# A change to a kernel

A Trainium2 kernel in raw Bass. Each change is traced through the code before it is run; then its result is given, and at the end why.

## The inputs

From the reference program:

~~~python
D_MODEL = 1024
BATCH = 1
SEQ = 512
DEPTH = 2
GLA_HEADS = 4
GLA_DK = 64
GLA_DV = 128
GLA_GATE_RANK = 16
GLA_GATE_TEMP = 16.0
GLA_CHUNK = 64
NSA_HEADS = 8
NSA_KV_GROUPS = 2
NSA_HPG = NSA_HEADS // NSA_KV_GROUPS
NSA_DH = 64
NSA_CMP_BLOCK = 32
NSA_CMP_STRIDE = 16
NSA_CMP_HIDDEN = 128
NSA_SEL_BLOCK = 64
NSA_TOPN = 16
NSA_WINDOW = 512
NSA_QBLOCK = 128
NSA_BRANCHES = 3
SGU_WIDTH = 2 * D_MODEL
SGU_GROUPS = 8
SGU_CHUNK = 128
FFN_HIDDEN = 4 * D_MODEL
NORM_EPS = 1e-6
NEG_BIG = -1e30
POS_BIG = 1e30
EVEN_PROJ_SIZES = (GLA_HEADS * GLA_DK, GLA_HEADS * GLA_DK, GLA_HEADS * GLA_DV, GLA_GATE_RANK, GLA_HEADS * GLA_DV, NSA_HEADS * NSA_DH, NSA_KV_GROUPS * NSA_DH, NSA_KV_GROUPS * NSA_DH, NSA_KV_GROUPS * NSA_DH, NSA_KV_GROUPS * NSA_DH, NSA_KV_GROUPS * NSA_DH, NSA_KV_GROUPS * NSA_DH, NSA_HEADS * NSA_BRANCHES)
EVEN_PROJ_WIDTH = sum(EVEN_PROJ_SIZES)
EVEN_MIX_WIDTH = GLA_HEADS * GLA_DV + NSA_HEADS * NSA_DH
DEPTH_2 = 1
HEAD_DIM = 64
N_HEADS_B = 4
def setup_inputs(seed=0):
    out = dict(first_inputs(seed))
    for name, value in second_inputs(seed + 1).items():
        if name != "x":
            out[name + "_2"] = value
    return out
def setup_inputs(seed=0):
    import zlib
    import numpy as np
    out = dict(_drawn_inputs(seed))
    spreads = {}
    factors = {'nsa_gate_b': 4.701,
     'o_ln_g': 3.8,
     'o_ln_b': 8.0,
     'b_ada_2': 6.216,
     'norm_mix_2': 8.0,
     'norm_ffn_2': 8.0,
     'norm_final_2': 2.781}
    for name, (base, spread) in spreads.items():
        noise = np.random.default_rng([zlib.crc32(name.encode()), seed]).standard_normal(out[name].shape)
        drawn = base * np.exp(spread * noise) if base else spread * noise
        out[name] = jnp.asarray(drawn.astype(out[name].dtype))
    for name, factor in factors.items():
        out[name] = (out[name] * factor).astype(out[name].dtype)
    return out
~~~

## The kernel

This version passes the check below. Parts that the changes do not touch are left out, as marked.

~~~python
from contextlib import ExitStack
import numpy as np
import concourse.bass as bass
from concourse import mybir
F32 = mybir.dt.float32
F32R = mybir.dt.float32r
I32 = mybir.dt.int32
ALU = mybir.AluOpType
ACT = mybir.ActivationFunctionType
AX = mybir.AxisListType
P = 128
SEQ, D = 512, 1024
NT = SEQ // P
# ... lines 14 to 17 left out
HD = 64
# ... lines 19 to 64 left out
def program(nc, A, out):
# ... lines 66 to 81 left out
    with ctx:
# ... lines 83 to 86 left out
        def place(name, shape, at_kb, dt=F32):
            stack = ExitStack()
            if at_kb:
                arena[0] += 1
                stack.enter_context(nc.sbuf_tensor(f"pad{arena[0]}", [P, int(at_kb * KB_)], F32))
            t = stack.enter_context(nc.sbuf_tensor(name, shape, dt))
            stack.close()
            return t
# ... lines 95 to 101 left out
        key_parts = place("key_parts", [P, 4, SEQ], 0, F32R)
        g1_row = sb("g1_row", [P, D])
# ... lines 104 to 129 left out
        W_, M_, R_, E_, X_, Y_ = 0, 4, 20, 24, 34, 66
        work = place("work", [P, 2, SEQ], W_)
        const_rows = place("const_rows", [P, 3, P], W_)
        m = place("m", [P, NT, D], M_)
        row_gain = place("row_gain", [P, D], R_)
        x_hi = place("x_hi", [P, DK, SEQ], X_, F32R)
        x_lo = place("x_lo", [P, DK, SEQ], X_ + 16, F32R)
        h2_hi = place("h2_hi", [P, 12, SEQ], Y_, F32R)
        h2_lo = place("h2_lo", [P, 12, SEQ], Y_ + 24, F32R)
        ada_w = place("ada_w", [P, 2, 1024], Y_ + 48)
        ada_acc = place("ada_acc", [P, 2, 1024], E_)
        e_t = place("e_t", [P, 8, SEQ], Y_)
        nq_s = place("nq_s", [P, 8, SEQ], Y_ + 16, F32R)
        key_parts_y = place("key_parts_y", [P, 2, SEQ], Y_ + 32, F32R)
        x_c = place("x_c", [P, 4, SEQ], Y_ + 36)
        o_gla = place("o_gla", [P, 4, SEQ], Y_ + 36)
        g_v = place("g_v", [P, NT, 512], Y_ + 44)
        v_sw = place("v_sw", [P, NT, 4, HD], Y_ + 52)
        k_end = place("k_end", [P, 2, SEQ], Y_ + 56.25)
        k_end_t = place("k_end_t", [P, 2, P], Y_ + 60.25)
        gla_mask = place("gla_mask", [P, P], Y_ + 61.25)
        key_part_k = place("key_part_k", [P, SEQ], Y_ + 60.25, F32R)
        cmp_one = place("cmp_one", [P, NT, 32], Y_ + 61.75)
        cmp_hid = place("cmp_hid", [P, 4, 32], Y_ + 62.25)
        k_cmp = place("k_cmp", [P, 2, 32], Y_ + 62.75)
        cmp_add = place("cmp_add", [P, NT, 32], Y_ + 63)
        cmp_x = [place("cmp_x_k", [P, 2, 8, 2, CMP_N], W_), place("cmp_x_v", [P, 2, 8, 2, CMP_N], M_)]
        cmp_rows = place("cmp_rows", [P, P], M_ + 4)
        v_cmp = place("v_cmp", [P, NT, 2, HD], W_)
        gn_sum = place("gn_sum", [P, SEQ], W_ + 2)
        key_hi = [[key_parts[:, 0, :], key_parts[:, 1, :]], [key_parts[:, 2, :], key_parts[:, 3, :]]]
        key_lo = [[key_parts_y[:, 0, :], key_parts_y[:, 1, :]], [key_part_f[:, :], key_part_k[:, :]]]
        cmp_w1 = [place("cmp_w1_k", [P, 16, P], E_), place("cmp_w1_v", [P, 16, P], Y_ + 8)]
        am = place("am", [P, 2, 2, P], E_ + 8)
        cum = place("cum", [P, 2, SEQ], M_)
        t1 = place("t1", [P, 2, SEQ], M_ + 4)
        state = place("state", [P, 2, 8, P], M_ + 8)
        gn_square = place("gn_square", [P, 4, SEQ], M_ + 8)
        cmp_p = place("cmp_p", [P, 8, NT, 32], M_)
        cmp_pt = place("cmp_pt", [P, 8, P], M_ + 4)
        w_gate = place("w_gate", [P, 256], R_)
        gate_rows = place("gate_rows", [P, NG_COLS], R_ + 1)
        cmp_w2 = place("cmp_w2", [P, 2, HD], R_ + 1.5)
        keep = place("keep", [P, SEQ], R_ + 2)
# ... lines 174 to 180 stand in the diff
        gla_lo = place("gla_lo", [P, 4, SEQ], X_ + 16, F32R)
        u_t = place("u_t", [P, 8, SEQ], M_)
        v_ln = place("v_ln", [P, NT, SGU], Y_ + 32)
        y_hi = place("y_hi", [P, 16, SEQ], Y_, F32R)
        y_lo = place("y_lo", [P, NT, SGU], Y_ + 32, F32R)
        w_s = place("w_s", [P, 8, P], E_)
        w_sum = place("w_sum", [P, 8, P], E_)
        w_st = place("w_st", [P, 8, P], E_ + 4)
        bn = place("bn", [P, NT, 4, 6], E_ + 8)
        mv = place("mv", [P, NT, 2], E_ + 8.75)
        b_s_row = place("b_s_row", [P, 8, P], R_)
        small_row = place("small_row", [P, P], E_ + 9)
        q_k = place("q_k", [P, 12, SEQ], Y_)
        gate_t = place("gate_t", [P, 2 * DK, SEQ], Y_)
        bias_near = place("bias_near", [P, SLOTS, 256], Y_ + 24)
        bias_far = place("bias_far", [P, 2, SLOTS, 224], Y_ + 28)
        q_kb = place("q_kb", [P, 4, SEQ], Y_ + 36)
        f_tmp = place("f_tmp", [P, SEQ], Y_ + 44)
        f_cols = place("f_cols", [P, NT, 4], Y_ + 44)
        o_rows = place("o_rows", [P, 2, P], Y_ + 46)
        f_pick = place("f_pick", [P, 4], Y_ + 47, F32R)
        v_ab = place("v_ab", [P, NT, 1024], M_)
        causal_row = place("causal_row", [P, SEQ], W_)
        f_two = place("f_two", [P, SEQ], W_ + 2, F32R)
        s_prob = place("s_prob", [P, 2, SEQ], E_)
        s_prob_t = place("s_prob_t", [P, 2, SEQ], R_)
        yt_hi = place("yt_hi", [P, 4, SEQ], Y_ + 48, F32R)
        yt_lo = place("yt_lo", [P, 4, SEQ], Y_ + 56, F32R)
        mg_hi = place("mg_hi", [P, DK, SEQ], X_, F32R)
        mg_lo = place("mg_lo", [P, DK, SEQ], X_ + 16, F32R)
        col_no = place("col_no", [P, 260], Y_ + 48, I32)
        col_f = place("col_f", [P, 260], Y_ + 50)
        dist = place("dist", [P, 2, 256], Y_ + 52)
        dist_i = place("dist_i", [P, 256], Y_ + 54, I32)
        bad = place("bad", [P, 3, 256], Y_ + 55)
        head_at = {1: (Y_ + 8, Y_ + 28, Y_ + 16, Y_ + 36), 2: (Y_, Y_ + 24, Y_ + 16, Y_ + 40),
                   3: (Y_, Y_ + 8, Y_ + 16, E_), 4: (Y_, Y_ + 24, Y_ + 16, Y_ + 40),
                   5: (Y_ + 8, Y_ + 28, Y_ + 16, Y_ + 36)}
        head_hi, head_lo = [{(p, i): place(f"head_{kind}{p}{i}", [P, TILE], at[2 * i + (kind == "lo")], F32R)
                             for p, at in head_at.items() for i in range(2)} for kind in ("hi", "lo")]
        ps = ctx.enter_context(nc.psum_tensor("ps", [P, 8, 512], F32))
# ... lines 222 to 251 left out
        n_scored, n_maxed, n_exped, n_scaled, n_turned, n_copied, n_valued, n_taken = (sem(x) for x in (
            "n_scored", "n_maxed", "n_exped", "n_scaled", "n_turned", "n_copied", "n_valued", "n_taken"))
# ... lines 254 to 280 left out
        w_g1, w_g2 = rows(A["w_ffn_in_2"][0]), rows(A["w_ffn_out_2"][0])
        def by8(t, s):
            return t[:, s, :].rearrange("p (k c) -> p k c", k=8)
        def head_by8(t, p, i):
            return t[p, i][:, :].rearrange("p (k c) -> p k c", k=8)
        def v_b(t):
            return t[:, TILE:2 * TILE + 32].rearrange("p (k c) -> p k c", k=8)
        def by4(t, s):
            return t[:, s, :].rearrange("p (k c) -> p k c", k=4)
        def by2(t, s):
            return t[:, s, :].rearrange("p (k c) -> p k c", k=2)
        PASSES = ["e_out", "f0_down0", "f0_down1", "f0_down2", "o_out", "f1_down0", "f1_down1",
                  "f1_down2", "s_out", "g_down0", "g_down1"]
        def h2_base(name):
            base = {"f0_0": 0, "f0_1": 12, "f0_2": 24, "f1_0": 32, "f1_1": 44, "f1_2": 56, "g_0": 64, "g_1": 76}
            return base[name]
        HALVED = ("e_out", "f0_down2", "o_out", "f1_down2", "s_out", "g_down1")
        def sum_done(pass_no, t):
            st = S[PASSES[pass_no]]
            if PASSES[pass_no] in HALVED:
                return st.done + st.count - 2 + ((1, 2, 3, 5) if pass_no == 10 else (1, 2, 4, 5))[t]
            return st.done + st.count - 1 + t + 1
        HEADS = {1: "f0_up0", 2: "o_u0", 3: "f1_up0", 4: "s_qk", 5: "g_up0"}
        def x_base(p, a):
            return DK + 2 * DK * (p - 1) + DK * a
        def turned_piece(p, a, k):
            bank_ = 4 * a + (S[HEADS[p]].unit + (0, 1, 0, 1, 2, 3, 2, 3)[k]) % 4
            c = (0, 0, 1, 1, 0, 0, 1, 1)[k] * 256
            return ps[:, bank_, c:c + 256]
        mixed_after = {6: (0, 1), 7: (2, 3), 8: (4,), 9: (5, 6), 10: (7, 8), 11: (9,), 12: (10, 11), 13: (12, 13),
                       14: (14,), 15: (15,)}
        m_adds = {2: 0, 3: 2, 6: 4, 7: 6}
        CONTINUED = ("f0_down1", "f0_down2", "f1_down1", "f1_down2", "g_down1")
        GOES_ON = ("f0_down0", "f0_down1", "f1_down0", "f1_down1", "g_down0")
        ada_taken_at = {(0, 1): {1: 0, 4: 1}, (1, 1): {1: 3}, (1, 2): {0: 4}}
        ada_column = {0: 0, 1: 1, 3: 2, 4: 3}
        N_UNITS_E = [(it, t, half) for it in range(4) for t in (3, 1, 2, 0) for half in range(2)]
        N_N = len(N_UNITS_E)
        DENSE_E = 2 * E_IN.index("gr0")
# ... lines 320 to 325 stand in the diff
        def r_during(u):
            return [(x, u - at) for x, at in r_first.items() if at <= u < at + DK]
        def r_finished(u):
            return [x for x, k in r_during(u) if k == DK - 1]
        S_UNITS = [(dil_, it, t, half) for dil_ in (True, False) for it in range(2) for t in range(NT) for half in range(2)]
        N_S = len(S_UNITS)
        class Filler:
            def __init__(self):
                self.units = []
                for name, kind in (("s_qkb", "turned"), ("s_vb", "straight"), ("s_gate", "turned"),
                                   ("s_upa", "up")):
                    st = S[name]
                    for i in range(st.count):
                        for f in range(st.per):
                            self.units.append((name, kind, i, f))
                self.steps = [(j, k) for j in range(len(self.units)) for k in range(self.depth(j))]
                self.first = S["s_qkb"].unit
                before, after = DK, (4, 4)
                n = len(self.steps) - before - sum(after)
                self.bounds = [0, before] + [before + n * (u + 1) // N_S for u in range(N_S)]
                for count in after:
                    self.bounds.append(self.bounds[-1] + count)
            def depth(self, j):
                return {"up": 2, "straight": 4}.get(self.units[j][1], DK)
            def during(self, phase):
                return self.steps[self.bounds[phase]:self.bounds[phase + 1]]
            def fill_of(self, pair):
                return self.during(2 * pair + 1) + self.during(2 * pair + 2)
            def ends(self, pair):
                steps = self.fill_of(pair)
                return [(j, at < len(steps) // 2) for at, (j, k) in enumerate(steps) if k == self.depth(j) - 1]
            def finished(self, phase):
                return [j for j, k in self.during(phase) if k == self.depth(j) - 1]
            def tile(self, j):
                name, kind, i, f = self.units[j]
                return S[name].first + i
            def closes(self, j):
                return j + 1 == len(self.units) or self.tile(j + 1) != self.tile(j)
            def unit(self, j):
# ... lines 365 to 376 left out
        def _(sp):
# ... lines 378 to 388 left out
            def load_listed(name, w, cols):
                for i, c in enumerate(cols):
# ... lines 391 to 408 left out
            def load_e(i):
# ... lines 410 to 416 left out
                elif name in two:
                    load(i, s, [(by8(w_raw, s)[:, :, q * P:(q + 1) * P], w_e[:, :, c:c + P])
                                for q, c in enumerate(two[name])])
# ... lines 420 to 442 left out
            for i, chunk in enumerate(E_OUT):
                n = S["e_out"].first + i
                load(n, n % 2, [(by2(w_raw, n % 2), w_eo[:, 2 * chunk:2 * chunk + 2, :])])
            sp.wait_ge(n_taken, N_N // 2)
# ... lines 447 to 490 left out
        def _(pool):
# ... lines 492 to 520 left out
            nc.gpsimd.memset(v_cmp[:, :, :, :], 0.0).then_inc(e_masks, 1)
# ... lines 522 to 526 left out
            def ada_chunk(cc):
# ... lines 528 to 538 left out
                if cc in (2, 5):
                    row_ = g1_row if cc == 2 else g2_row
# ... lines 541 to 584 left out
        def _(act):
# ... lines 586 to 720 left out
            def take_in(x):
# ... lines 722 to 740 left out
                elif name == "kc":
                    for g in range(2):
                        lo = ps[g * HD:(g + 1) * HD, bank_, :]
                        nc.scalar.activation(x_c[0:HD, 2 * f + g, :], lo, ACT.Copy)
                        o = nc.scalar.activation(x_c[HD:P, 2 * f + g, 0:SEQ - 1], lo[:, 1:SEQ], ACT.Copy)
# ... lines 746 to 759 left out
                else:
                    if f == 0:
                        act.wait_ge(bank_free, 4 + 18)
                    o = nc.scalar.activation(v_sw[:, 2 * f:2 * f + 2, :, :], src.rearrange("p (t x d) -> p t x d", t=2, x=4),
# ... lines 764 to 799 left out
            def cmp_keep(w):
                act.wait_ge(cmp_turned, w + 1)
                nc.scalar.activation(cmp_pt[:, 4 * w:4 * w + 4, :], ps[:, 7, :].rearrange("p (h q) -> p h q", h=4),
# ... lines 803 to 815 left out
            def in_between(x):
# ... lines 817 to 838 left out
                if x == 13:
# ... lines 840 to 842 left out
                    for t in range(NT):
                        r = slice(32 * t, 32 * t + 32)
                        o = nc.scalar.activation(v_cmp[r, t, :, :], ps[r, 7, 192:320].rearrange("p (g c) -> p g c", g=2), ACT.Copy)
                    o.then_inc(cmp_act, 1)
                if x == 14:
                    cmp_copy(0)
                if x == 15:
                    cmp_exp(0)
                if x == 16:
                    keep_o(7)
                    act.wait_ge(gla_oe, 8)
                    for hd in range(GLA_HEADS):
                        o = nc.scalar.activation(gn_square[:, hd, :], o_gla[:, hd, :], ACT.Square)
                    o.then_inc(gn_sq, 1)
                    cmp_exp(1)
                if x == 17:
                    cmp_keep(0)
                if x == 18:
                    cmp_keep(1)
            st = S["e_in"]
            for x in range(DENSE_E):
                if x == 1:
                    split_hi(2, 0, loaded(2), 1)
                elif x % 2 == 0 and 2 < x < 18:
                    n = x // 2 + 1
                    split_hi(n, n % 2, loaded(n), x)
                ahead_of(x)
                if x == 17:
                    split_hi(10, 0, loaded(10), 18)
                take_in(x)
                in_between(x)
            def n_stat(u):
                return att_stat[:, u % 2, :]
            def n_exp(u, z):
                it, t, half = N_UNITS_E[u]
                nk = P * (t + 1)
                act.wait_ge(n_maxed, 2 * u + z + 1)
                if u >= 2:
                    act.wait_ge(n_turned, 2 * (u - 2) + z + 1)
                nc.scalar.activation(n_prob[:, u % 2, z, 0:nk], ps[:, 2 * (u % 2) + z, 0:nk], ACT.Exp, scale=-1.0,
                                     bias=n_stat(u)[:, z:z + 1], accum_out=n_stat(u)[:, 2 + z:3 + z]).then_inc(n_exped, 1)
            def n_copy(u, z):
# ... lines 885 to 893 stand in the diff
            def gla_high(hd):
                act.wait_ge(gla_value, hd + 1)
                nc.scalar.activation(gla_hi[:, hd, :], o_gla[:, hd, :], ACT.Copy).then_inc(gla_hi_ready, 1)
            def split_hi_part(n, part):
                if part == 0:
                    act.wait_ge(w_loaded[n % 2], loaded(n))
                    act.wait_ge(mm_done, 2 * (n - 1))
                c = slice(part * TILE // 2, (part + 1) * TILE // 2)
                o = nc.scalar.activation(w_hi[:, n % 2, c], w_raw[:, n % 2, c], ACT.Copy)
                if part:
                    o.then_inc(w_hi_ready, 1)
            for u in range(2):
                n_exp(u, 0)
                n_exp(u, 1)
            take_r(DENSE_E)
            for u in range(N_N):
                n_copy(u, 0)
                n_copy(u, 1)
                if u + 2 < N_N:
                    n_exp(u + 2, 0)
                    n_exp(u + 2, 1)
                if u:
                    for x in r_finished(u - 1):
                        take_r(x)
                if u in hi_parts:
                    split_hi_part(*hi_parts[u])
            n = len(E_IN) + 1
            split_hi(n, n % 2, loaded(n), 2 * len(E_IN))
# ... lines 922 to 927 stand in the diff
                split_next(S["e_out"], i, i % 2, i // 2)
            post(0, 4, False, 0, 1)
            def mlp_up(l, part):
                st, base = S[f"f{l}_up{part}"], h2_base(f"f{l}_{part}")
                def turn(i, q, it):
                    if part or i > 1:
                        split_next(st, i, q, it)
                    for f in range(2):
                        unit_wait(st, i, f)
                        act.wait_ge(h2_ready, i * 2 + (base + f + 1))
                        nc.scalar.activation(work[:, f, :], ps[:, bank(st, q, f), :], ACT.Relu).then_inc(bank_free, 1)
                if part:
                    tiles(act, st, turn)
                    return
                for i in range(st.count):
                    turn(i, i % 2, i // 2)
            def mlp_layer(l, first_pass, e):
                mlp_up(l, 0)
                splits(f"f{l}_down0")
                copy_sum(first_pass)
                mlp_up(l, 1)
                splits(f"f{l}_down1")
                mlp_up(l, 2)
                splits_halved(f"f{l}_down2")
                if l == 0:
                    act.wait_ge(ada_rows, 1)
                    act.dma_start(w_s[:, :, :], A["o_w_s"][0].rearrange("g t s -> t g s")).then_inc(ws_loaded, 16)
                post(first_pass + 2, e, True, {0: 4, 1: 12}[l], {0: 2, 1: 4}[l])
            act.wait_ge(mod_rows_loaded, 48)
            nc.scalar.activation(c_col[:, :], c_col[:, :], ACT.Silu).then_inc(c_ready, 1)
            mlp_layer(0, 1, 12)
            def gelu_u(st, i, f, j):
                unit_wait(st, i, f)
                if j >= 8:
                    act.wait_ge(y_value, j - 7)
                nc.scalar.activation(u_t[:, j % 8, :], ps[:, (st.unit + 2 * i + f) % 4, :],
                                     ACT.Gelu_apprx_tanh).then_inc(bank_free, 1)
            def y_high(f):
# ... lines 966 to 1175 left out
        def _(dve):
# ... lines 1177 to 1434 left out
                if x == 16:
                    cmp_max(1)
                if x == 17:
                    cmp_scale(1)
                    keys_low(x)
                    dve.wait_ge(gn_ms, 1)
                    nc.vector.reciprocal(gn_sum[:, :], gn_sum[:, :]).then_inc(gn_rs, 1)
                if x == 19:
                    for hd in range(GLA_HEADS):
                        gn_scale(hd)
            for x in range(DENSE_E):
                if x % 2 == 0 and x:
                    n = x // 2 + 1
                    split_lo(n, n % 2)
                if 12 <= x < 16:
                    heads_low(x)
                if x == 16:
                    keys_low(x)
                in_between(x)
            def n_stat(u):
                return att_stat[:, u % 2, :]
            def n_max(u, z):
                it, t, half = N_UNITS_E[u]
                nk = P * (t + 1)
                scores = ps[:, 2 * (u % 2) + z, 0:nk]
                dve.wait_ge(n_scored, 2 * u + z + 1)
                nc.vector.tensor_tensor_reduce(
                    out=scores, in0=scores, in1=n_causal[:, SEQ - nk:SEQ], scale=-1.0, scalar=3.0e38,
                    op0=ALU.add, op1=ALU.min, accum_out=n_stat(u)[:, z:z + 1]).then_inc(n_maxed, 1)
            def n_scale(u):
                it, t, half = N_UNITS_E[u]
                hd, nk, st_ = 2 * it + half, P * (t + 1), n_stat(u)
                dve.wait_ge(n_exped, 2 * u + 2)
                chain.link(nc.vector.reciprocal(st_[:, 4:6], st_[:, 2:4]))
                for z in range(2):
                    part = n_prob[:, u % 2, z, 0:nk]
                    nc.vector.tensor_scalar(part, part, st_[:, 4 + z:5 + z], branch_gate[:, t, 3 * hd + 1 + z:3 * hd + 2 + z],
                                            ALU.mult, ALU.mult).then_inc(n_scaled, 1)
# ... lines 1473 to 1480 stand in the diff
                hd = x - DENSE_E
                if hd == 0:
                    dve.wait_ge(bank_free, 4 + DENSE_E)
                dve.wait_ge(r_tanh, hd + 1)
                nc.vector.scalar_tensor_tensor(e_t[:, 4 + hd, :], e_t[:, 4 + hd, :], 1.0, ps[:, 7, :],
                                               ALU.add, ALU.mult).then_inc(bank_free, 1)
            def gla_part(hd):
                dve.wait_ge(gla_hi_ready, hd + 1)
                nc.vector.tensor_tensor(gla_lo[:, hd, :], o_gla[:, hd, :], gla_hi[:, hd, :].bitcast(F32),
                                        ALU.subtract).then_inc(gla_ready, 1)
            def split_lo_part(n, part):
                dve.wait_ge(w_hi_ready, n + 1)
                c = slice(part * TILE // 2, (part + 1) * TILE // 2)
                o = nc.vector.tensor_tensor(w_lo[:, n % 2, c], w_raw[:, n % 2, c], w_hi[:, n % 2, c].bitcast(F32), ALU.subtract)
                if part:
                    o.then_inc(w_lo_ready, 1)
            for u in range(2):
                n_max(u, 0)
                n_max(u, 1)
            n_scale(0)
# ... lines 1501 to 1508 stand in the diff
                if u > 1:
                    for x in r_finished(u - 2):
                        gate_r(x)
                if u and u + 1 < N_N:
# ... lines 1513 to 1519 stand in the diff
                gla_part(hd)
            for i in range(1, 3):
                split_next(S["e_out"], i, i % 2)
            post(0, 4, False, 1, 1)
            def two_parts(hi, lo, src):
                chain.link(nc.vector.tensor_copy(hi, src))
                return nc.vector.tensor_tensor(lo, src, hi.bitcast(F32), ALU.subtract)
            def mlp_up(l, part):
                st = S[f"f{l}_up{part}"]
                columns = ada_taken_at.get((l, part), {})
                for i in range(st.count):
                    if part or i > 1:
                        split_next(st, i, i)
                    for f in range(2):
                        if f and i in columns:
                            ada_columns(columns[i])
                        taken(st, i, f)
                        blk = slice(i * 2 + f, i * 2 + f + 1)
                        r = work[:, f:f + 1, :]
                        chain.link(nc.vector.tensor_tensor(r, r, r, ALU.mult))
                        two_parts(h2_hi[:, blk, :], h2_lo[:, blk, :], r).then_inc(h2_ready, 1)
            def ada_columns(cc):
                j = ada_column[cc]
                dve.wait_ge(ada_spread, j + 1)
                chain.link(nc.vector.tensor_reduce(col_mod[:, j, :], ada_acc[:, 1, :].rearrange("p (k c) -> p k c", c=P),
                                                   AX.X, ALU.add))
                chain.link(nc.vector.tensor_tensor(col_mod[:, j, :], col_mod[:, j, :],
                                                   b_ada_col[:, DK * cc:DK * cc + DK], ALU.add))
                if j % 2 == 0:
                    nc.vector.tensor_copy(col_bias[:, j // 2, :], col_mod[:, j, :]).then_inc(ada_mod, 1)
                else:
                    p = 4 + j // 2
                    nc.vector.scalar_tensor_tensor(col_gain[:, p, :], col_mod[:, j, :], 1.0, col_gain[:, p, :],
                                                   ALU.add, ALU.mult).then_inc(ada_mod, 1)
            def mlp_layer(l, first_pass, e):
                mlp_up(l, 0)
                splits(f"f{l}_down0")
                mlp_up(l, 1)
# ... lines 1558 to 1687 left out
            def take_pair(pair):
                dil_, it, t, half = S_UNITS[2 * pair]
                blk, toks = (it if dil_ else 2 + it), slice(t * P, (t + 1) * P)
                src, hi, lo = ps[:, 5, P:2 * P] if dil_ else ps[:, 4, 0:P], yt_hi[:, blk, toks], yt_lo[:, blk, toks]
                if dil_:
                    src = src.rearrange("p (r i) -> p r i", r=4)
                    hi, lo = (x.rearrange("p (i r) -> p r i", r=4) for x in (hi, lo))
# ... lines 1695 to 1699 left out
                nc.vector.tensor_tensor(lo, src, hi.bitcast(F32), ALU.subtract).then_inc(a_taken, 1)
# ... lines 1701 to 1739 left out
            for pair in range(N_S // 2):
# ... lines 1741 to 1768 left out
                for at, (j, early) in enumerate(filler.ends(pair)):
                    take_up(j)
                    if pair + 1 == N_S // 2 and at in (2, 4):
                        split_half(S["s_upb"].first, at // 2 - 1)
# ... lines 1773 to 1803 left out
            for a in range(2):
                for t in (2 * a, 2 * a + 1):
                    dve.wait_ge(mm_done, sum_done(8, t))
                    dve.wait_ge(ada_rows, 1)
                    chain.link(nc.vector.tensor_tensor(m[:, t, :], bank_pair(t), g1_row[:, :], ALU.mult))
# ... lines 1809 to 1883 left out
        def _(pe):
# ... lines 1885 to 1912 left out
            def head_tile(p, st, i, a, first, between=None):
                n, toks, base = st.first + i, slice(256 * a, 256 * a + 256), x_base(p, a)
                hi, lo = head_by8(head_hi, p, i), head_by8(head_lo, p, i)
                pe.wait_ge(w_hi_ready, n + 1)
                if first:
# ... lines 1918 to 1921 left out
                    for k, f in ([(k, f) for f in range(2) for k in range(begun)] +
                                 [(k, f) for k in range(begun, DK) for f in range(2)]):
                        pe.wait_ge(x_ready, base + max(k + 1, begun + f if begun else 1))
                        o = mm3(ps[:, (st.unit + 2 * i + f) % 4, toks], hi[:, k, f * P:(f + 1) * P],
                                lo[:, k, f * P:(f + 1) * P], x_hi[:, k, toks], x_lo[:, k, toks],
# ... lines 1927 to 1930 left out
                for f in range(2):
                    dst, blk = ps[:, (st.unit + 2 * i + f) % 4, toks], slice(f * P, (f + 1) * P)
                    if a == 0:
                        pe.wait_ge(bank_free, st.unit + 2 * i + f + 1)
                    for k in range(DK):
                        nc.tensor.matmul(dst, hi[:, k, blk], x_hi[:, k, toks], start=(k == 0), stop=False)
                        nc.tensor.matmul(dst, hi[:, k, blk], x_lo[:, k, toks], start=False, stop=False)
# ... lines 1938 to 1940 left out
                for f in range(2):
                    dst, blk = ps[:, (st.unit + 2 * i + f) % 4, toks], slice(f * P, (f + 1) * P)
                    for k in range(DK):
                        o = nc.tensor.matmul(dst, lo[:, k, blk], x_hi[:, k, toks], start=False, stop=(k == DK - 1))
                    if a:
                        o.then_inc(mm_done, 1)
            def turned_tile(st, i, source=None, q=None, after=None):
                s = (st.first + (i if q is None else q)) % 2
                pe.wait_ge(w_lo_ready, i + (st.first + 1))
                hi, lo = by8(w_hi, s), by8(w_lo, s)
                for f in range(2):
# ... lines 1952 to 1954 left out
                    for k in range(DK):
                        if source is not None and f == 0:
                            pe.wait_ge(x_ready, DK * source + k + 1)
                        o = mm3(ps[:, b_, :], hi[:, k, blk], lo[:, k, blk], x_hi[:, k, :], x_lo[:, k, :],
# ... lines 1959 to 1969 left out
            def straight_tile(st, i, q):
                s = (st.first + q) % 2
                pe.wait_ge(w_lo_ready, i + (st.first + 1))
                hi, lo = by8(w_hi, s), by8(w_lo, s)
                for t in range(NT):
# ... lines 1975 to 1977 left out
                    for k in range(DK):
                        toks = slice(t * P, (t + 1) * P)
                        o = mm3(ps[:, b_, (t % 2) * 256:(t % 2) * 256 + 256], x_hi[:, k, toks], x_lo[:, k, toks],
                                hi[:, k, :], lo[:, k, :], k == 0, k == DK - 1)
                    if t % 2:
                        o.then_inc(mm_done, 1)
            def wide_tile(st, i):
                s, (j, part) = (st.first + i) % 2, divmod(i, 2)
                pe.wait_ge(w_lo_ready, st.first + i + 1)
                hi, lo = by4(w_hi, s), by4(w_lo, s)
                for t in range(NT):
                    toks = slice(t * P, (t + 1) * P)
                    if part == 0:
                        pe.wait_ge(bank_free, st.unit + 4 * j + t + 1)
                    for q in range(4):
                        k = 4 * part + q
                        o = mm3(ps[:, (st.unit + t) % 4, :], x_hi[:, k, toks], x_lo[:, k, toks], hi[:, q, :], lo[:, q, :],
# ... lines 1995 to 2033 left out
            def summed(name, pass_no, a_hi, a_lo, ready=None, base=0, by_token=False, before=None, order=(2, 3, 0, 1)):
                st = S[name]
                def part(i, t):
# ... lines 2037 to 2040 left out
                    s, toks = (st.first + i) % 2, slice(t * P, (t + 1) * P)
                    hi, lo = by2(w_hi, s), by2(w_lo, s)
                    for half in range(2):
                        for kk in range(2):
                            k, cols = i * 2 + kk, slice(half * 512, half * 512 + 512)
                            lo_part = a_lo[:, t, k * P:(k + 1) * P] if by_token else a_lo[:, k, toks]
                            o = mm3(ps[:, 2 * t + half, :], a_hi[:, k, toks], lo_part, hi[:, kk, cols], lo[:, kk, cols],
# ... lines 2048 to 2079 left out
            def dense(x, middle):
# ... lines 2081 to 2085 left out
                hi, lo = by8(w_hi, s), by8(w_lo, s)
# ... lines 2087 to 2091 left out
                elif name in ("gv0", "gv1", "vs_vw"):
                    for t in (2 * f, 2 * f + 1):
                        for k in range(DK):
                            toks = slice(t * P, (t + 1) * P)
                            o = mm3(ps[:, bank_, (t % 2) * 256:(t % 2) * 256 + 256], x_hi[:, k, toks], x_lo[:, k, toks],
                                    hi[:, k, :], lo[:, k, :], k == 0, k == DK - 1)
                        if t % 2 == 0:
                            middle(x)
                else:
                    blk = slice(f * P, (f + 1) * P)
                    for k in range(DK):
                        o = mm3(ps[:, bank_, :], hi[:, k, blk], lo[:, k, blk], x_hi[:, k, :], x_lo[:, k, :],
# ... lines 2104 to 2183 left out
            def scores_gla(v):
                b_, t = divmod(v, 4)
                toks = slice(t * P, (t + 1) * P)
# ... lines 2187 to 2189 left out
                for j in range(2):
                    r = slice(j * HD, (j + 1) * HD)
                    nc.tensor.matmul(ps[:, 3 + j, 0:P], e_t[r, 2 + b_, toks], e_t[r, b_, toks], start=True, stop=True)
            def turn_gla(v):
                b_, t = divmod(v, 4)
                toks = slice(t * P, (t + 1) * P)
                nc.tensor.transpose(ps[:, 3, P:2 * P], k_end[:, b_, toks], ident[:, :]).then_inc(gla_a, 1)
# ... lines 2197 to 2264 left out
                    cmp_hidden(x - 10)
                if x == 12:
                    cmp_turn_back()
                if x == 13:
                    cmp_keys()
                if x == 14:
                    cmp_products(0)
                if x == 16:
                    cmp_scores(1)
                if x in (17, 18):
                    cmp_turn(x - 17)
                if x == 19:
                    gn_spreads()
            def n_scores(u):
                it, t, half = N_UNITS_E[u]
                hd, g, nk, toks = 2 * it + half, it // 2, P * (t + 1), slice(t * P, (t + 1) * P)
                if u >= 2:
                    pe.wait_ge(n_exped, 2 * u - 2)
                elif u:
                    pe.wait_ge(gn_done, 1)
                else:
                    pe.wait_ge(bank_free, 4 + DENSE_E)
                for z in range(2):
                    dst = ps[:, 2 * (u % 2) + z, 0:nk]
                    nc.tensor.matmul(dst, nq_s[:, hd, toks], key_hi[z][g][:, 0:nk], start=True, stop=False)
                    nc.tensor.matmul(dst, nq_s[:, hd, toks], key_lo[z][g][:, 0:nk],
                                     start=False, stop=True).then_inc(n_scored, 1)
            def n_turn(u, z):
                it, t, half = N_UNITS_E[u]
                pe.wait_ge(n_scaled, 2 * u + z + 1)
                if u:
                    pe.wait_ge(n_copied, 2 * (u - 1) + z + 1)
                else:
                    pe.wait_ge(gn_done, 2 + 2 * z)
                for i in range(t + 1):
                    o = nc.tensor.transpose(ps[:, 4 + 2 * z, i * P:(i + 1) * P], n_prob[:, u % 2, z, i * P:(i + 1) * P], ident[:, :])
                o.then_inc(n_turned, 1)
            def n_values(pair, z):
# ... lines 2303 to 2317 stand in the diff
                i, f = divmod(x, 2)
                if k == 0:
                    pe.wait_ge(w_lo_ready, i + 1)
                    pe.wait_ge(cmp_kept, 2)
                    if x > DENSE_E:
                        pe.wait_ge(bank_free, 4 + x)
                hi, lo, blk = by8(w_hi, i % 2), by8(w_lo, i % 2), slice(f * P, (f + 1) * P)
                o = mm3(ps[:, 7, :], hi[:, k, blk], lo[:, k, blk], x_hi[:, k, :], x_lo[:, k, :], k == 0, k == DK - 1)
                if k == DK - 1:
                    o.then_inc(mm_done, 1)
            for k in range(2):
                fill_r(DENSE_E, k)
            n_scores(0)
            n_scores(1)
            for k in range(2, DK):
                fill_r(DENSE_E, k)
            def e_part(i, t):
                st = S["e_out"]
                pe.wait_ge(w_lo_ready, st.first + i + 1)
                s, toks = (st.first + i) % 2, slice(t * P, (t + 1) * P)
                hi, lo = by2(w_hi, s), by2(w_lo, s)
                src_hi, src_lo = (gla_hi, gla_lo) if E_OUT[i] < 2 else (nsa_hi, nsa_lo)
                for half in range(2):
                    for kk in range(2):
                        k, cols_ = (2 * E_OUT[i] + kk) % 4, slice(half * 512, half * 512 + 512)
                        o = mm3(ps[:, 2 * t + half, :], src_hi[:, k, toks], src_lo[:, k, toks], hi[:, kk, cols_], lo[:, kk, cols_],
                                i == 0 and kk == 0, i == 3 and kk == 1)
                return o
# ... lines 2346 to 2354 stand in the diff
                    fill_r(x, k)
            pe.wait_ge(n_taken, N_N // 4)
            pe.wait_ge(n_exped, 2 * (N_N - 1))
            pe.wait_ge(w_lo_ready, S["e_out"].first + 1)
            e_part(0, 0)
            n_values(N_N // 2 - 1, 0)
            n_values(N_N // 2 - 1, 1)
            e_part(0, 1)
            pe.wait_ge(n_taken, N_N // 2)
            pe.wait_ge(bank_free, 4 + 2 * len(E_IN))
            e_part(0, 2)
            e_part(0, 3).then_inc(mm_done, 1)
            pe.wait_ge(gla_ready, 4)
            for t in range(NT):
                o = e_part(1, t)
            o.then_inc(mm_done, 1)
            tail("e_out", e_part, 1)
            def mlp_layer(l, first_pass, frees):
                for part in range(3):
                    st = S[f"f{l}_up{part}"]
                    if part:
                        pe.wait_ge(acc_free, frees + 2 * part)
                    if part == 0:
                        head(1 if l == 0 else 3)
                    for i in range(0 if part else 2, st.count):
                        turned_tile(st, i)
                    summed(f"f{l}_down{part}", first_pass + part, h2_hi, h2_lo, h2_ready, 2 + h2_base(f"f{l}_{part}"),
                           before=2 + 2 * l)
            mlp_layer(0, 1, 0)
            def mixed(f):
                if f == 0:
                    pe.wait_ge(ln_done, 4)
                    pe.wait_ge(ws_copied, 2)
                if f >= 4:
                    pe.wait_ge(mix_evac, f - 3)
                for t in range(NT):
                    o = nc.tensor.matmul(ps[:, 4 + f % 4, t * P:(t + 1) * P], v_ln[:, t, f * P:(f + 1) * P],
                                         w_st[:, f // 2, :], start=True, stop=True)
                o.then_inc(mix_mm, 1)
# ... lines 2394 to 2416 left out
            def far_unit(x):
# ... lines 2418 to 2422 left out
                hi, lo, blk = by8(w_hi, s), by8(w_lo, s), slice(f * P, (f + 1) * P)
                for k in range(DK):
                    o = mm3(ps[:, (st.unit + 2 + x) % 4, :], hi[:, k, blk], lo[:, k, blk], x_hi[:, k, :], x_lo[:, k, :],
# ... lines 2426 to 2439 left out
            def s_scores(u):
                s = u % 2
                dil_, it, t, half = S_UNITS[u]
                r, toks = slice(half * HD, (half + 1) * HD), slice(t * P, (t + 1) * P)
# ... lines 2444 to 2447 left out
                if not dil_:
                    n, hd = P * (t + 1), 2 * it + half
                    nc.tensor.matmul(ps[:, s, 0:n], q_kb[r, it, toks], q_kb[r, 2 + it, 0:n], start=True, stop=False)
# ... lines 2451 to 2514 left out
            def fill(j, k):
# ... lines 2516 to 2524 left out
                hi, lo = by8(w_hi, s), by8(w_lo, s)
                if kind == "up":
                    if f == 0 and k == 0:
                        pe.wait_ge(a_taken, N_S // 4)
                    hi, lo, cols = by2(w_hi, s), by2(w_lo, s), slice(f * P, (f + 1) * P)
                    o = mm3(ps[:, bank_, :], hi[:, k, cols], lo[:, k, cols], yt_hi[:, k, :], yt_lo[:, k, :], k == 0, k == 1)
                elif kind == "straight":
                    hi, lo, toks = v_b(w_hi_all), v_b(w_lo_all), slice(f * P, (f + 1) * P)
                    for kk in (2 * k, 2 * k + 1):
                        o = mm3(ps[:, bank_, 0:260], x_hi[:, kk, toks], x_lo[:, kk, toks],
                                hi[:, kk, :], lo[:, kk, :], kk == 0, kk == DK - 1)
                else:
                    blk = slice(f * P, (f + 1) * P)
                    o = mm3(ps[:, bank_, :], hi[:, k, blk], lo[:, k, blk], x_hi[:, k, :], x_lo[:, k, :],
# ... lines 2539 to 2550 left out
            def pair_scores(pair):
                dil_, it, t, _ = S_UNITS[2 * pair]
                heads, toks = [(half, slice(half * HD, (half + 1) * HD)) for half in range(2)], slice(t * P, (t + 1) * P)
# ... lines 2554 to 2556 left out
                if not dil_:
                    n = P * (t + 1)
                    for s, r in heads:
                        nc.tensor.matmul(ps[:, s, 0:n], q_kb[r, it, toks], q_kb[r, 2 + it, 0:n], start=True, stop=False)
# ... lines 2561 to 2613 left out
            for name, first in (("s_upb", 2),):
# ... lines 2615 to 2617 left out
                hi, lo = by2(w_hi, s), by2(w_lo, s)
                for f in range(DK):
# ... lines 2620 to 2622 left out
                    for k in range(2):
                        o = mm3(ps[:, (st.unit + f) % 4, :], hi[:, k, cols], lo[:, k, cols],
# ... lines 2625 to 2650 left out
~~~

## The check

Each version is built for the chip and then run in the instruction-level simulator with its race detector on. The run must end, and the outputs must be finite and agree with the reference within bounds. A version can fail by a data race, a semaphore race, a deadlock, NaN or inf, wrong values, a read of memory that it has not written, or a refusal by the build. The simulator fills memory that was never written with NaN and refuses most reads of bytes that still belong to an earlier tile.

## Change 1, to the kernel above

~~~diff
--- before.py
+++ after.py
@@ -174,7 +174,8 @@
         n_causal = place("n_causal", [P, SEQ], R_ + 2)
         n_prob = place("n_prob", [P, 2, 2, SEQ], E_)
         n_prob_t = [place("n_prob_t0", [P, 2, SEQ], M_ + 8), place("n_prob_t1", [P, 2, SEQ], M_ + 12),
-                    place("n_prob_t2", [P, 2, SEQ], Y_ + 56.25)]
+                    g1_row[:, :].rearrange("p (z c) -> p z c", z=2), place("n_prob_t3", [P, 2, SEQ], M_),
+                    place("n_prob_t4", [P, 2, SEQ], Y_ + 56.25)]
         nsa_hi = place("nsa_hi", [P, 4, SEQ], Y_, F32R)
         nsa_lo = place("nsa_lo", [P, 4, SEQ], Y_ + 44, F32R)
         gla_hi = place("gla_hi", [P, 4, SEQ], X_, F32R)
@@ -320,6 +321,8 @@
         def e_unit(x):
             return {1: (1, 0), 2: (0, 1)}.get(x, divmod(x, 2))
         r_first = {DENSE_E + 1: 2, DENSE_E + 2: 12, DENSE_E + 3: 22}
+        def valued_with(pair):
+            return (pair - 1, pair) if pair else (0,)
         E_OUT = (2, 0, 1, 3)
         hi_parts = {2: (11, 0), 3: (11, 1), 11: (12, 0), 12: (12, 1)}
         lo_parts = {4: (11, 0), 5: (11, 1), 13: (12, 0), 14: (12, 1)}
@@ -885,9 +888,9 @@
                 it, t, half = N_UNITS_E[u]
                 nk = P * (t + 1)
                 act.wait_ge(n_turned, 2 * u + z + 1)
-                if u >= 3:
-                    act.wait_ge(n_valued, 2 * ((u - 3) // 2) + z + 1)
-                nc.scalar.activation(n_prob_t[u % 3][:, z, 0:nk], ps[:, 4 + 2 * z, 0:nk], ACT.Copy).then_inc(n_copied, 1)
+                if u >= 5:
+                    act.wait_ge(n_valued, 2 * ((u - 5) // 2) + z + 1)
+                nc.scalar.activation(n_prob_t[u % 5][:, z, 0:nk], ps[:, 4 + 2 * z, 0:nk], ACT.Copy).then_inc(n_copied, 1)
             def take_r(x):
                 act.wait_ge(mm_done, x + 1)
                 nc.scalar.activation(e_t[:, 4 + x - DENSE_E, :], ps[:, 7, :], ACT.Tanh, scale=0.5).then_inc(r_tanh, 1)
@@ -922,6 +925,7 @@
             for hd in range(GLA_HEADS):
                 gla_high(hd)
             act.wait_ge(n_maxed, 2 * N_N)
+            act.wait_ge(n_valued, N_N - 4)
             cload(g1_row[:, :], A["b_ada_2"][0, 2048:3072].partition_broadcast(P), mod_rows_loaded)
             cload(g2_row[:, :], A["b_ada_2"][0, 5120:6144].partition_broadcast(P), mod_rows_loaded)
             for i in range(1, 3):
@@ -1473,8 +1477,9 @@
             def n_take(pair):
                 it, t, half = N_UNITS_E[2 * pair]
                 toks = slice(t * P, (t + 1) * P)
-                src, hi, lo = ps[:, 5, 0:P], nsa_hi[:, it, toks], nsa_lo[:, it, toks]
-                dve.wait_ge(n_valued, 2 * pair + 2)
+                q = pair % 2 * P
+                src, hi, lo = ps[:, 5, q:q + P], nsa_hi[:, it, toks], nsa_lo[:, it, toks]
+                dve.wait_ge(n_valued, 2 * (pair + (pair % 2 and pair < N_N // 2 - 1)) + 2)
                 chain.link(nc.vector.tensor_copy(hi, src))
                 nc.vector.tensor_tensor(lo, src, hi.bitcast(F32), ALU.subtract).then_inc(n_taken, 1)
             def gate_r(x):
@@ -1501,8 +1506,9 @@
             n_scale(1)
             gate_r(DENSE_E)
             for u in range(N_N):
-                if u % 2 == 0 and u >= 4:
-                    n_take((u - 4) // 2)
+                if u % 4 == 0 and u >= 4:
+                    for pair in valued_with((u - 4) // 2):
+                        n_take(pair)
                 if u + 2 < N_N:
                     n_max(u + 2, 0)
                     n_max(u + 2, 1)
@@ -1513,7 +1519,8 @@
                     n_scale(u + 1)
                 if u in lo_parts:
                     split_lo_part(*lo_parts[u])
-            n_take(N_N // 2 - 2)
+            for pair in valued_with(N_N // 2 - 2):
+                n_take(pair)
             n_take(N_N // 2 - 1)
             split_lo(len(E_IN) + 1, (len(E_IN) + 1) % 2)
             for hd in range(GLA_HEADS):
@@ -2303,15 +2310,16 @@
                 it, t, half = N_UNITS_E[2 * pair]
                 g = it // 2
                 pe.wait_ge(n_copied, 2 * (2 * pair + 1) + z + 1)
-                if z == 0 and pair:
+                if z == 0 and pair % 2:
                     pe.wait_ge(n_taken, pair)
+                q = pair % 2 * P
                 for i in range(t + 1):
                     for half in range(2):
-                        o = nc.tensor.matmul(ps[half * HD:(half + 1) * HD, 5, 0:P], v_sw[:, i, 2 * z + g, :],
-                                             n_prob_t[(2 * pair + half) % 3][:, z, i * P:(i + 1) * P],
+                        o = nc.tensor.matmul(ps[half * HD:(half + 1) * HD, 5, q:q + P], v_sw[:, i, 2 * z + g, :],
+                                             n_prob_t[(2 * pair + half) % 5][:, z, i * P:(i + 1) * P],
                                              start=(z == 0 and i == 0), stop=False)
                 for half in range(2 * z):
-                    o = nc.tensor.matmul(ps[half * HD:(half + 1) * HD, 5, 0:P], v_cmp[:, t, g, :], cmp_pt[:, 2 * it + half, :],
+                    o = nc.tensor.matmul(ps[half * HD:(half + 1) * HD, 5, q:q + P], v_cmp[:, t, g, :], cmp_pt[:, 2 * it + half, :],
                                          start=False, stop=True)
                 o.then_inc(n_valued, 1)
             def fill_r(x, k):
@@ -2346,9 +2354,10 @@
             for u in range(N_N):
                 if u + 2 < N_N:
                     n_scores(u + 2)
-                if u >= 3 and u % 2:
-                    n_values((u - 3) // 2, 0)
-                    n_values((u - 3) // 2, 1)
+                if u % 4 == 3:
+                    for pair in valued_with((u - 3) // 2):
+                        n_values(pair, 0)
+                        n_values(pair, 1)
                 n_turn(u, 0)
                 n_turn(u, 1)
                 for x, k in r_during(u):
~~~

### Trace

1. The diff, in order.
- Placement: `n_prob_t` grows from three tiles to five. Slot 2 becomes a view of `g1_row`, slot 3 lies at `M_`, and slot 4 takes the old `Y_ + 56.25`.
- New `valued_with(pair)`: `(pair - 1, pair)`, or `(0,)` for pair 0.
- ACT `n_copy`: reuse distance 5, with its wait on `n_valued`.
- ACT: one more wait, `n_valued >= N_N - 4`, before the load into `g1_row`.
- DVE `n_take`: column offset `q` in bank 5, and a later wait for odd pairs.
- DVE loop and tail: takes are grouped by two.
- PE `n_values`: offset `q`, slot modulo 5, `n_taken` wait on odd pairs only.
- PE loop: values at `u % 4 == 3`, two pairs at a time.

2. Coverage. `N_UNITS_E` has 4·4·2 = 32 units, so there are 16 pairs.
- PE: u=3 gives pair 0, u=7 gives 1 and 2, u=11 gives 3 and 4, u=31 gives 13 and 14. `n_values(N_N // 2 - 1, ...)` gives 15.
- DVE: u=4 takes 0, u=8 takes 1 and 2, u=28 takes 11 and 12. The tail takes 13, 14, then 15.
- Each pair occurs once, in rising order on both engines, so counts 2·pair+z+1 and pair+1 keep their meaning.

3. Is a slot overwritten before it is read? Unit u reuses the slot of u−5, which belongs to pair (u−5)//2.
- u=5 waits 1 and 2, which is pair 0. u=7 waits 3 and 4, pair 1. u=31 waits 27 and 28, pair 13.
- `wait_ge(n_valued, 2 * ((u - 5) // 2) + z + 1)` therefore names the last reader of that z half.
- Reading side: for pair 2, `wait_ge(n_copied, 2 * (2 * pair + 1) + z + 1)` is 11 or 12, so both units 4 and 5 are copied in that half. PE and ACT use the same modulo.

4. Can the new wait in `n_copy` deadlock against the delayed values?
- n_copy(7) needs pair 1, issued in PE trip 7 before `n_turn(7, 0)`, which n_copy(7) needs anyway.
- Before those values PE runs n_scores(9), needing `n_exped` 16, that is unit 7. n_exp(7) stands in ACT trip 5, after n_copy(5), which needs only pair 0 from PE trip 3.
- n_values(2) needs n_copied 12, also n_copy(5).
- n_copy(11) needs pair 3, from PE trip 11. That needs `n_taken >= 3`, which DVE supplies at u=8, and pair 4 needs unit 9, whose copy waits on pair 2.
- At PE trip 31, pair 13 needs n_taken 13 (DVE u=28), and pair 14 needs unit 29. No wait in these trips points forward.

5. DVE side. At u=8, n_take(1) waits 2·(1+1)+2 = 6 and n_take(2) waits 6.
- PE reaches 6 in trip 7. Its n_scores(9) needs exp of unit 7, whose max came in DVE trip 5; unit 5 was scaled in DVE trip 4. Nothing needed lies behind the take.
- At u=28 the wait is 26, from PE trip 27. It needs exp of unit 27 (max at DVE 25) and the copy of unit 25 (scale at DVE 24).
- Tail: n_take(13) waits 30. n_take(15) has `pair < N_N // 2 - 1` false, so it waits 32, which exists. PE pair 15 waits n_taken 15, already given by pairs 13 and 14.
- Gates: the r fill of 2..9 is gated at DVE 11, and PE needs bank 7 again at 12. The last takes ahead of DVE 11 are those at u=8.

6. Bank 5: do PE writes meet DVE reads? The Trainium skill's PSUM page says that a PE write and a VectorE read in one bank and quadrant collide even at different columns.
- Pair 1 waits n_taken 1. Pairs 1 and 2 are then written back to back, while n_take(1) holds until 6, when both are finished.
- Pair 3 waits n_taken 3, so both reads are over. Pair 15 waits 15.
- The dropped wait on even pairs is covered: pair 2 follows pair 1, whose wait means pair 0 was taken from the same columns. Pair 14 follows pair 13's wait of 13, meaning pair 12 was taken.

7. Written bits. Pair 2's first matmul has `start=True` and clears the whole bank's bits in its quadrants, pair 1's columns included. That page says only bits are cleared, not data. Pair 1 had its last accumulation, `stop=True` on the `v_cmp` matmul, before pair 2 began, since PE matmuls complete in program order. The groups are not interleaved, so pair 1's values survive to n_take(1).

8. New bytes at `M_`: 4 KiB, KB 4 to 8.
- `cmp_p` is 8·4·32·4 = 4096 bytes there. `cmp_pt` starts at `M_ + 4`, so live `cmp_pt` is untouched.
- Is `cmp_p` still read at n_copy(3)? The name points to the source of the turn into `cmp_pt`, though the lines of `cmp_turn` are left out. `act.wait_ge(cmp_turned, w + 1)` in cmp_keep(0) and (1) precedes n_copy on the same ACT queue, so both turns have ended. DVE's cmp_scale(1) stands before the turn in the printed order at x=17.
- `cum` shares those bytes with `cmp_p`, so it was already dead.
- `m` covers them later. SP's `wait_ge(n_taken, N_N // 2)` stands before the omitted loads, and DVE's post follows the e_out sums. Slots 0 and 1 lie within `m` as well.

9. New bytes in `g1_row`: 1024 floats equal 2·512, and the rearranged view slices as [P, z, nk].
- Slot 2 serves units 2, 7, 12, 17, 22 and 27. Unit 27 is pair 13, and count 28 is pair 13 with z=1. `act.wait_ge(n_valued, N_N - 4)` is exactly 28, so the DMA into `g1_row` starts after the last read.
- PE reaches 28 in trip 31 without anything ACT issues after that wait.
- The visible load into `g1_row` is this one, and ACT's Silu and `c_ready` come after it. Pool's earlier lines on `g1_row` are partly left out; none printed touches it in this phase.

10. Slot 4 at `Y_ + 56.25` is first written at u=4, later than the old slot 2 at u=2, so the dead `k_end` is no nearer. Operands stay fp32 in SBUF for ACT and PE, and bank 5 columns reach 255 of 512. Only columns below nk are read, and each was copied.

11. End of phase. `wait_ge(n_taken, N_N // 4)` is 8, pairs 0..7, which are the its 0 and 1 that e_part(0, ·) reads. Bank 5 is rewritten by e_part(0, 2) after n_taken 16.

12. Weighing. No cycle, reuse or bank conflict was found. The riskiest access is slot 2 in `g1_row` against the bias load, closed by `act.wait_ge(n_valued, N_N - 4)`. Residual doubt lies in omitted users of `g1_row` and `cmp_p`. The forecast is a pass.

Verdict before the run: it passes the check (chance of passing: 88 in 100).

### Result

The version read memory that it had not written, or went out of bounds.

~~~text
RuntimeError: Attempt to read data for sbuf tensor key_parts (id: 10) accessed memory that's potentially conflicting with
  - g1_row (line 84, 
~~~

## Trying a fix

The message, cut after "line 84, ", refuses a read of `key_parts` because its bytes now belong to `g1_row`. `place("key_parts", [P, 4, SEQ], 0, F32R)` closes its stack at once, and `sb("g1_row", [P, D])` follows, so `g1_row` likely takes the first 4 KiB: `key_hi[0][0]` and `key_hi[0][1]`. The new view of `g1_row` in `n_prob_t` lets `n_copy(2)` overwrite them. `n_scores(6)` waits for unit 4's exponentials, which ACT issues after that copy, and still needs those keys. Step 9 missed this overlay. A repair must keep copies off the keys until the last score. Distance 4 suffices: copy 6 waits on pair 1, whose values need copies only up to 5. Four slots need no new bytes, and the added ACT wait loses its purpose.

~~~diff
--- before.py
+++ after.py
@@ -175,6 +175,5 @@
         n_prob = place("n_prob", [P, 2, 2, SEQ], E_)
         n_prob_t = [place("n_prob_t0", [P, 2, SEQ], M_ + 8), place("n_prob_t1", [P, 2, SEQ], M_ + 12),
-                    g1_row[:, :].rearrange("p (z c) -> p z c", z=2), place("n_prob_t3", [P, 2, SEQ], M_),
-                    place("n_prob_t4", [P, 2, SEQ], Y_ + 56.25)]
+                    place("n_prob_t2", [P, 2, SEQ], Y_ + 56.25), place("n_prob_t3", [P, 2, SEQ], M_)]
         nsa_hi = place("nsa_hi", [P, 4, SEQ], Y_, F32R)
         nsa_lo = place("nsa_lo", [P, 4, SEQ], Y_ + 44, F32R)
@@ -889,7 +888,7 @@
                 nk = P * (t + 1)
                 act.wait_ge(n_turned, 2 * u + z + 1)
-                if u >= 5:
-                    act.wait_ge(n_valued, 2 * ((u - 5) // 2) + z + 1)
-                nc.scalar.activation(n_prob_t[u % 5][:, z, 0:nk], ps[:, 4 + 2 * z, 0:nk], ACT.Copy).then_inc(n_copied, 1)
+                if u >= 4:
+                    act.wait_ge(n_valued, 2 * ((u - 4) // 2) + z + 1)
+                nc.scalar.activation(n_prob_t[u % 4][:, z, 0:nk], ps[:, 4 + 2 * z, 0:nk], ACT.Copy).then_inc(n_copied, 1)
             def take_r(x):
                 act.wait_ge(mm_done, x + 1)
@@ -926,5 +925,4 @@
                 gla_high(hd)
             act.wait_ge(n_maxed, 2 * N_N)
-            act.wait_ge(n_valued, N_N - 4)
             cload(g1_row[:, :], A["b_ada_2"][0, 2048:3072].partition_broadcast(P), mod_rows_loaded)
             cload(g2_row[:, :], A["b_ada_2"][0, 5120:6144].partition_broadcast(P), mod_rows_loaded)
@@ -2317,5 +2315,5 @@
                     for half in range(2):
                         o = nc.tensor.matmul(ps[half * HD:(half + 1) * HD, 5, q:q + P], v_sw[:, i, 2 * z + g, :],
-                                             n_prob_t[(2 * pair + half) % 5][:, z, i * P:(i + 1) * P],
+                                             n_prob_t[(2 * pair + half) % 4][:, z, i * P:(i + 1) * P],
                                              start=(z == 0 and i == 0), stop=False)
                 for half in range(2 * z):
~~~

No copy touches `g1_row`, so the keys stay intact until `n_maxed` reaches 64. The new risk is a cycle: `n_copy(6)` waits for values in PE trip 7, which need `n_exped` 16 and copy 5, both earlier on ACT; `n_copy(30)` likewise waits for trip 31, which needs copy 29. Slot 3 at `M_` now lasts until pair 15, inside the `n_taken` 16 wait. Left-out users of `M_` are the remaining doubt, so a pass is likely. Chance of passing: 86 in 100.

The patched version passed the check.

The run confirms four slots outside `g1_row`: the build, the ordering and the values all hold, though the patched version was not run on a chip. This removes the early write; `g1_row` and `key_parts` still share bytes. The grouping of pairs stays; the fifth slot goes, so `n_copy(6)` now waits for pair 1 where distance 5 asked only for pair 0. The message itself reports that `g1_row` and `key_parts` share bytes; that these are the first 4 KiB of `key_parts` rests on left-out lines of `sb`. Dropping the wait on `N_N - 4` was not tested alone.

## Why change 1 failed

Rule: a tile from `place` owns its bytes only until another tile that shares them is written, because `stack.close()` frees the allocation before `place` returns. Before the change, `act.wait_ge(n_maxed, 2 * N_N)` held the load into `g1_row` until every score had been read.

A chip would be harmed (not run): the code itself orders the overwrite before later score reads, so scores would come from probabilities.

The trace in hindsight. Step 9 went wrong. It asked when `g1_row` is loaded again and closed with "none printed touches it in this phase", having searched for the name and never asked which bytes the name covers. Step 12 repeated that closure.

The printed lines gave the hint: an `sb` allocation right after a `place` at 0, and `key_hi[z][g]` read in `n_scores` throughout the phase. Step 9 treated only `act.wait_ge(n_valued, N_N - 4)` as the guard. That protects slot 2's own readers and says nothing of the keys; the patched version drops it along with the view.

The recounts in steps 2 to 7 of pairs, waits and `n_valued` values hold for the five slots they describe.

To carry over. When a change uses an existing persistent buffer as scratch earlier than before, work out which temporarily placed tiles share its address, and find their last use; an existing wait before the buffer's old first write is a hint of it.
